# A change to a kernel

A Trainium2 kernel in Tile for eight cores. Each change is traced through the code before it is run; then its result is given, and at the end why.

## The reference

~~~python
import jax, jax.numpy as jnp
from jax import lax
import numpy as np
D_MODEL = 1024
BATCH = 1
SEQ = 2048
DEPTH = 1
DEC_BATCH = 1
DEC_SEQ = 1024
PAST_LEN = 128
MIX_WIDTH = D_MODEL
FOURIER_WIDTH = MIX_WIDTH // 2
FOURIER_GROUP_DIM = 128
FOURIER_GROUPS = FOURIER_WIDTH // FOURIER_GROUP_DIM
SGU_WIDTH = MIX_WIDTH - FOURIER_WIDTH
SGU_HEAD_DIM = 128
SGU_HEADS = SGU_WIDTH // SGU_HEAD_DIM
CHUNK = 128
IN_COLS = FOURIER_WIDTH + 2 * SGU_WIDTH
D_FF = 2816
CONV_WIDTH = 3
EPS = 1e-6
kernel_name = "fnet_gmlp_hybrid_encoder"
def _rmsnorm(x, g):
    xf = x.astype(jnp.float32)
    y = xf * lax.rsqrt(jnp.mean(xf * xf, axis=-1, keepdims=True) + EPS)
    return (y * g.astype(jnp.float32)).astype(x.dtype)
def _token_mixer(h, w_in, sgu_norm, w_spatial, b_spatial, w_out):
    b, s, _ = h.shape
    z = h @ w_in
    zf = z[..., :FOURIER_WIDTH].reshape(b, s, FOURIER_GROUPS, FOURIER_GROUP_DIM)
    f = jnp.fft.fft2(zf.astype(jnp.float32), axes=(1, 3), norm="ortho").real
    f = f.astype(h.dtype).reshape(b, s, FOURIER_WIDTH)
    zs = jax.nn.gelu(z[..., FOURIER_WIDTH:])
    u = zs[..., :SGU_WIDTH]
    v = zs[..., SGU_WIDTH:].reshape(b, s, SGU_HEADS, SGU_HEAD_DIM)
    v = _rmsnorm(v, sgu_norm)
    v = v.reshape(b, s // CHUNK, CHUNK, SGU_HEADS, SGU_HEAD_DIM)
    sv = jnp.einsum('hpq,bnqhc->bnphc', w_spatial, v) + b_spatial.T[None, None, :, :, None]
    g = u * sv.reshape(b, s, SGU_WIDTH)
    return jnp.concatenate([f, g], axis=-1) @ w_out
def _channel_mixer(h, w_up, conv_w, conv_b, w_down):
    a = h @ w_up
    ap = jnp.pad(a, ((0, 0), (1, 1), (0, 0)))
    a = ap[:, :-2] * conv_w[0] + ap[:, 1:-1] * conv_w[1] + ap[:, 2:] * conv_w[2] + conv_b
    gate, up = a[..., :D_FF], a[..., D_FF:]
    return (jax.nn.gelu(gate) * up) @ w_down
def _trunk(x, pre_mix_norm, w_in, sgu_norm, w_spatial, b_spatial, w_out, post_mix_norm,
           pre_ffn_norm, w_up, conv_w, conv_b, w_down, post_ffn_norm):
    for l in range(DEPTH):
        m = _token_mixer(_rmsnorm(x, pre_mix_norm[l]), w_in[l], sgu_norm[l],
                         w_spatial[l], b_spatial[l], w_out[l])
        x = x + _rmsnorm(m, post_mix_norm[l])
        c = _channel_mixer(_rmsnorm(x, pre_ffn_norm[l]), w_up[l], conv_w[l], conv_b[l], w_down[l])
        x = x + _rmsnorm(c, post_ffn_norm[l])
    return x
def setup_float32(seed: int = 0) -> dict:
    key = jax.random.key(0)
    ks = jax.random.split(key, 16)
    f32 = jnp.float32
    nrm = lambda k, shp, sc: jax.random.normal(k, shp, f32) * sc
    gain = lambda k, shp: 1.0 + 0.05 * jax.random.normal(k, shp, f32)
    return {
        "x_prompt": jax.random.normal(ks[0], (BATCH, SEQ, D_MODEL), f32),
        "x_sample": jax.random.normal(ks[1], (DEC_BATCH, DEC_SEQ, D_MODEL), f32),
        "pre_mix_norm": gain(ks[2], (DEPTH, D_MODEL)),
        "w_in": nrm(ks[3], (DEPTH, D_MODEL, IN_COLS), D_MODEL ** -0.5),
        "sgu_norm": gain(ks[4], (DEPTH, SGU_HEADS, SGU_HEAD_DIM)),
        "w_spatial": nrm(ks[5], (DEPTH, SGU_HEADS, CHUNK, CHUNK), CHUNK ** -0.5),
        "b_spatial": nrm(ks[6], (DEPTH, SGU_HEADS, CHUNK), 0.02),
        "w_out": nrm(ks[7], (DEPTH, MIX_WIDTH, D_MODEL), MIX_WIDTH ** -0.5),
        "post_mix_norm": gain(ks[8], (DEPTH, D_MODEL)),
        "pre_ffn_norm": gain(ks[9], (DEPTH, D_MODEL)),
        "w_up": nrm(ks[10], (DEPTH, D_MODEL, 2 * D_FF), D_MODEL ** -0.5),
        "conv_w": nrm(ks[11], (DEPTH, CONV_WIDTH, 2 * D_FF), CONV_WIDTH ** -0.5),
        "conv_b": nrm(ks[12], (DEPTH, 2 * D_FF), 0.02),
        "w_down": nrm(ks[13], (DEPTH, D_FF, D_MODEL), D_FF ** -0.5),
        "post_ffn_norm": gain(ks[14], (DEPTH, D_MODEL)),
    }
def reference_float32(x_prompt, x_sample, pre_mix_norm, w_in, sgu_norm, w_spatial, b_spatial, w_out,
              post_mix_norm, pre_ffn_norm, w_up, conv_w, conv_b, w_down, post_ffn_norm):
    y_prompt = _trunk(x_prompt, pre_mix_norm, w_in, sgu_norm, w_spatial, b_spatial, w_out,
                      post_mix_norm, pre_ffn_norm, w_up, conv_w, conv_b, w_down, post_ffn_norm)
    y_sample = _trunk(x_sample, pre_mix_norm, w_in, sgu_norm, w_spatial, b_spatial, w_out,
                      post_mix_norm, pre_ffn_norm, w_up, conv_w, conv_b, w_down, post_ffn_norm)
    return (y_prompt, y_sample)
_drawn_inputs = setup_float32
def setup_float32(seed=0):
    import zlib
    import numpy as np
    out = dict(_drawn_inputs(seed))
    spreads = {}
    factors = {'b_spatial': 4.877, 'conv_b': 3.523}
    for name, (base, spread) in spreads.items():
        noise = np.random.default_rng([zlib.crc32(name.encode()), seed]).standard_normal(out[name].shape)
        drawn = base * np.exp(spread * noise) if base else spread * noise
        out[name] = __import__('jax').numpy.asarray(drawn.astype(out[name].dtype))
    for name, factor in factors.items():
        out[name] = (out[name] * factor).astype(out[name].dtype)
    return out
def setup_inputs():
    return {k: jnp.asarray(v).astype(jnp.bfloat16) for k, v in setup_float32(0).items()}
def reference(**inputs):
    out = reference_float32(**{k: v.astype(jnp.float32) for k, v in inputs.items()})
    return jax.tree.map(lambda v: v.astype(jnp.bfloat16), out)
~~~

## The kernel

This version passes the check below. Lines that stand in the diff are not repeated here, as marked.

~~~python
import ml_dtypes
import numpy as np
import concourse.bass as bass
import concourse.tile as tile
from concourse import mybir
BF = mybir.dt.bfloat16
F32 = mybir.dt.float32
ALU = mybir.AluOpType
ACTF = mybir.ActivationFunctionType
AX = mybir.AxisListType
GROUPS = [list(range(8))]
D = 1024
FF = 2816
NT = FF // 128
EPS = 1e-6
def input_shard_spec():
    return {}
def _tables():
    c = np.arange(128)
    d = np.arange(64)
    ta = np.cos(2 * np.pi * np.outer(c, d) / 128) / np.sqrt(128)
    t64 = np.cos(np.pi * c)[:, None] / np.sqrt(128)
    tb = np.sin(2 * np.pi * np.outer(c, np.arange(1, 64)) / 128) / np.sqrt(128)
    tch = np.concatenate([ta, t64, tb], axis=1)
    out = np.zeros((8, 128, 2, 8, 257), np.float64)
    p = np.arange(128)
    for i in range(8):
        kp = 128 * i + np.arange(129)
        ks = 128 * i + np.arange(128)
        for r in range(8):
            tp = 128 * r + 1 + p
            ang = 2 * np.pi * ((tp[:, None] * kp[None, :]) % 2048) / 2048
            w = np.where(tp == 1024, 0.5, 1.0)[:, None] / np.sqrt(2048)
            out[i, :, 0, r, :129] = np.cos(ang) * w
            out[i, :, 1, r, :129] = -np.sin(ang) * w
            ts = 128 * r + p
            ang = 2 * np.pi * ((ts[:, None] * ks[None, :]) % 1024) / 1024
            out[i, :, 0, r, 129:] = np.cos(ang) / np.sqrt(1024)
# ... lines 39 to 93 stand in the diff
            in_=tab_d[bass.ds(pid, 1), :, :].rearrange("o p f -> (o p) f"),
# ... lines 95 to 108 stand in the diff
            nc.sync.dma_start(out=wo_f[p0 : p0 + 64, ct, :], in_=wo[b : b + 64, :])
            nc.sync.dma_start(out=wo_r[p0 + 1 : p0 + 64, ct, :], in_=drev[g, 1:64, :])
        nc.sync.dma_start(
            out=wo_f[0:4, 2, :], in_=wo[0:512, :].rearrange("(g d) n -> g d n", g=4)[:, 64, :]
        )
        for g, d0, n, ct, p0 in ((0, 1, 63, 2, 4), (1, 1, 61, 2, 67), (1, 62, 2, 3, 0), (2, 1, 63, 3, 2), (3, 1, 63, 3, 65)):
# ... lines 115 to 127 stand in the diff
            r = work.tile([128, 4], F32, name="rstd", tag="rstd", bufs=8)
            nc.gpsimd.tensor_tensor(r[:rows_, :n], e[:rows_, :n], nhalf[:rows_, :n], ALU.pow)
            return r
        def meansq(src, rows_=128):
            junk = work.tile([128, D], BF, name="junk", tag="junk", bufs=2)
            ms = work.tile([128, 1], F32, name="ms", tag="ms", bufs=8)
# ... lines 134 to 186 stand in the diff
            inc = cc.remote_dma_broadcast_einops(
# ... lines 188 to 194 stand in the diff
        nc.tensor.transpose(ptv[:, 4, :4], srow[:], idn[:4, :4])
# ... lines 196 to 227 stand in the diff
            for ul in range(2):
                h = 2 * up + ul
                for k in range(8):
                    nc.tensor.matmul(
                        pu[:, ul, 0:384], lhsT=w_in[:, k, 512 + h * 128 : 640 + h * 128], rhs=hT[:, k, 0:384],
                        start=(k == 0), stop=(k == 7),
                    )
                nc.scalar.activation(uT[:, h, :], pu[:, ul, 0:384], ACTF.Gelu_apprx_tanh)
        gT = epool.tile([128, 4, 384], BF, name="gT")
        for h in range(4):
            ps = small()
            for c in range(3):
# ... lines 240 to 246 stand in the diff
            )
            nc.vector.tensor_tensor(gT[:, h, :], t[:].rearrange("p c q -> p (c q)"), uT[:, h, :], ALU.mult)
        for ct in range(4):
# ... lines 250 to 331 stand in the diff
        hmid = hall[:, 1:9, :]
        with tc.collective(replica_groups=GROUPS, shared_outs=[hmid], sems=1) as cc:
            inc = cc.remote_dma_broadcast_einops(
# ... lines 335 to 411 stand in the diff
~~~

## The check

Each version is built for the chip and then run in the instruction-level simulator with its race detector on. The run must end, and the outputs must be finite and agree with the reference within bounds. A version can fail by a data race, a semaphore race, a deadlock, NaN or inf, wrong values, a read of memory that it has not written, or a refusal by the build. The simulator fills memory that was never written with NaN and refuses most reads of bytes that still belong to an earlier tile. Tile gives a tile its slot at its first write; tiles of one tag take their slots in the order in which the code first writes them, while other ready work may be reordered; a deadlock over slots is found when the kernel is built. The race detector takes semaphore waits and drains, with what follows from them, as order. Queue order serves between TensorE's matmuls and transposes, except in the row-tile case below; on another engine it does not order a compute instruction's write after an earlier compute instruction's read, whatever the distance. It also counts as data races, when nothing orders them, two engines on one PSUM bank and 32-partition quadrant, reads included; two matmuls from different row tiles of one tiling mode into one bank and quadrant; and two Pool instructions in which different Q7 cores both read or both write the same 16 partitions, the cores being counted from each operand's start partition. A wait on an engine's compute instruction covers its earlier compute instructions. Most reads of SBUF or PSUM bytes last written under another tensor's name are refused, padding included.

## Change 1, to the kernel above

~~~diff
--- before.py
+++ after.py
@@ -39,55 +39,65 @@
             out[i, :, 1, r, 129:] = -np.sin(ang) / np.sqrt(1024)
     bf = ml_dtypes.bfloat16
     return tch.astype(bf), out.reshape(8, 128, 2 * 8 * 257).astype(bf)
-CB, CS, CA = 0, 1, 2
+CS, CB, CA = 0, 1, 2
+ORDER = (CA, CB, CS)
 def kernel(tc, ins, outs):
+    with tc.manual_schedule():
+        _kernel(tc, ins, outs)
+def _kernel(tc, ins, outs):
     nc = tc.nc
     xp, xs = ins["x_prompt"], ins["x_sample"]
     tch_np, tab_np = _tables()
     tch_d = nc.inline_tensor(tch_np, name="dft_channel_table")
     tab_d = nc.inline_tensor(tab_np, name="dft_token_table")
     idn_d = nc.inline_tensor(np.eye(128).astype(ml_dtypes.bfloat16), name="identity_table")
-    pid = nc.partition_id()
     from contextlib import ExitStack
     with ExitStack() as top:
         const = top.enter_context(tc.sbuf_pool(name="const", bufs=1))
         work = top.enter_context(tc.sbuf_pool(name="work", bufs=2))
         psum = top.enter_context(tc.psum_pool(name="psum", bufs=1))
-        def big():
-            return psum.tile([128, 2, 512], F32, name="pbig", tag="big", bufs=3)
-        def small():
-            return psum.tile([128, 512], F32, name="psm", tag="sm", bufs=2)
+        wpool = top.enter_context(tc.sbuf_pool(name="wup", bufs=4))
         early = ExitStack()
         epool = early.enter_context(tc.sbuf_pool(name="early", bufs=1))
+        def big():
+            return psum.tile([128, 2, 512], F32, name="pbig", tag="big", bufs=2)
+        def small():
+            return psum.tile([128, 512], F32, name="psm", tag="sm", bufs=4)
+        def tpt():
+            return psum.tile([128, 8, 128], BF, name="tp", tag="sm", bufs=4)
+        nc.scalar.preload_act_table(ACTF.Gelu_apprx_tanh)
+        idn = const.tile([128, 128], BF, name="idn")
+        nc.scalar.dma_start(out=idn[:], in_=idn_d[:, :])
+        def bcast(eng, name, ap, n):
+            t = const.tile([128, n], BF, name=name)
+            eng.dma_start(out=t[:], in_=ap.partition_broadcast(128))
+            return t
+        g1 = bcast(nc.scalar, "g1", ins["pre_mix_norm"][0], D)
+        tch = const.tile([128, 128], BF, name="tch")
+        nc.scalar.dma_start(out=tch[:], in_=tch_d[:, :])
+        pid = nc.sync.partition_id()
+        pid_v = nc.vector.partition_id()
         x_t = [const.tile([128, D], BF, name=f"x{c}") for c in range(3)]
+        x_e = epool.tile([2, D], BF, name="x_e")
+        w_in = epool.tile([128, 8, 1536], BF, name="w_in")
+        w_in_v = ins["w_in"][0].rearrange("(k p) c -> p k c", p=128)
         nc.sync.dma_start(out=x_t[CA][:], in_=xp[0, bass.ds(pid * 128, 128), :])
         nc.sync.dma_start(out=x_t[CB][:], in_=xp[0, bass.ds((15 - pid) * 128, 128), :])
-        nc.sync.dma_start(out=x_t[CS][:], in_=xs[0, bass.ds(pid * 128, 128), :])
-        x_e = epool.tile([2, D], BF, name="x_e")
+        nc.sync.dma_start(out=w_in[:, :, 0:256], in_=w_in_v[:, :, 0:256])
         nc.sync.dma_start(out=x_e[0:1, :], in_=xp[0, bass.ds((pid + 1) * 128, 1), :])
         nc.sync.dma_start(out=x_e[1:2, :], in_=xp[0, 0:1, :])
-        def bcast(name, ap, n):
-            t = const.tile([128, n], BF, name=name)
-            nc.scalar.dma_start(out=t[:], in_=ap.partition_broadcast(128))
-            return t
-        g1 = bcast("g1", ins["pre_mix_norm"][0], D)
-        idn = const.tile([128, 128], BF, name="idn")
-        nc.scalar.dma_start(out=idn[:], in_=idn_d[:, :])
-        w_in = epool.tile([128, 8, 1536], BF, name="w_in")
-        w_in_v = ins["w_in"][0].rearrange("(k p) c -> p k c", p=128)
-        nc.sync.dma_start(out=w_in[:, :, 0:512], in_=w_in_v[:, :, 0:512])
-        tch = const.tile([128, 128], BF, name="tch")
-        nc.scalar.dma_start(out=tch[:], in_=tch_d[:, :])
+        nc.sync.dma_start(out=x_t[CS][:], in_=xs[0, bass.ds(pid * 128, 128), :])
+        nc.sync.dma_start(out=w_in[:, :, 256:512], in_=w_in_v[:, :, 256:512])
         nc.sync.dma_start(out=w_in[:, :, 1024:1536], in_=w_in_v[:, :, 1024:1536])
         nc.sync.dma_start(out=w_in[:, :, 512:1024], in_=w_in_v[:, :, 512:1024])
         wsp = epool.tile([128, 4, 128], BF, name="wsp")
-        nc.scalar.dma_start(out=wsp[:], in_=ins["w_spatial"][0].rearrange("h p q -> p h q"))
+        nc.sync.dma_start(out=wsp[:], in_=ins["w_spatial"][0].rearrange("h p q -> p h q"))
         rows = epool.tile([44, 4, 128], BF, name="rows")
-        nc.scalar.dma_start(out=rows[:, 0:3, :], in_=ins["conv_w"][0].rearrange("j (t p) -> t j p", p=128))
-        nc.scalar.dma_start(out=rows[:, 3, :], in_=ins["conv_b"][0].rearrange("(t p) -> t p", p=128))
+        nc.sync.dma_start(out=rows[:, 0:3, :], in_=ins["conv_w"][0].rearrange("j (t p) -> t j p", p=128))
+        nc.sync.dma_start(out=rows[:, 3, :], in_=ins["conv_b"][0].rearrange("(t p) -> t p", p=128))
         srow = epool.tile([4, 128], BF, name="srow")
-        nc.scalar.dma_start(out=srow[:], in_=ins["sgu_norm"][0])
-        bsp = bcast("bsp", ins["b_spatial"][0].rearrange("h p -> (h p)"), 512)
+        nc.sync.dma_start(out=srow[:], in_=ins["sgu_norm"][0])
+        bsp = bcast(nc.sync, "bsp", ins["b_spatial"][0].rearrange("h p -> (h p)"), 512)
         tab = epool.tile([128, 2, 8, 257], BF, name="tab")
         nc.sync.dma_start(
             out=tab[:].rearrange("p a r k -> p (a r k)"),
@@ -95,14 +105,15 @@
         )
         wo_g = epool.tile([128, 4, D], BF, name="wo_g")
         wo = ins["w_out"][0]
-        nc.sync.dma_start(out=wo_g[:], in_=wo[512:1024, :].rearrange("(h p) n -> p h n", p=128))
-        wo_f = epool.tile([128, 4, D], BF, name="wo_f")
-        wo_r = epool.tile([128, 4, D], BF, name="wo_r")
         drev = nc.dram_tensor("wo_rev", [4, 64, D], BF)
         nc.sync.dma_start(
             out=drev[:, 1:64, :], in_=wo[0:512, :].rearrange("(g d) n -> g d n", g=4)[:, 127:64:-1, :]
         )
-        nc.gpsimd.memset(wo_r[:], 0.0)
+        nc.sync.dma_start(out=wo_g[:], in_=wo[512:1024, :].rearrange("(h p) n -> p h n", p=128))
+        wo_f = epool.tile([128, 4, D], BF, name="wo_f")
+        wo_r = epool.tile([128, 4, D], BF, name="wo_r")
+        nc.gpsimd.memset(wo_r[:, 0:2, :], 0.0)
+        nc.gpsimd.memset(wo_r[0:4, 2, :], 0.0)
         for g in range(4):
             ct, p0 = g // 2, 64 * (g % 2)
             b = 128 * g
@@ -115,13 +126,26 @@
             b = 128 * g
             nc.sync.dma_start(out=wo_f[p0 : p0 + n, ct, :], in_=wo[b + d0 : b + d0 + n, :])
             nc.sync.dma_start(out=wo_r[p0 : p0 + n, ct, :], in_=drev[g, d0 : d0 + n, :])
-        g2 = bcast("g2", ins["post_mix_norm"][0], D)
-        g3 = bcast("g3", ins["pre_ffn_norm"][0], D)
-        g4 = bcast("g4", ins["post_ffn_norm"][0], D)
+        g2 = bcast(nc.sync, "g2", ins["post_mix_norm"][0], D)
+        g3 = bcast(nc.sync, "g3", ins["pre_ffn_norm"][0], D)
+        wup_v = ins["w_up"][0].rearrange("(k p) c -> p k c", p=128)
+        wup = {}
+        def load_up(i):
+            wg = wpool.tile([128, 8, 256], BF, name="wg", tag="wg")
+            wu = wpool.tile([128, 8, 256], BF, name="wu", tag="wu")
+            nc.sync.dma_start(out=wg[:], in_=wup_v[:, :, i * 256 : i * 256 + 256])
+            nc.sync.dma_start(out=wu[:], in_=wup_v[:, :, FF + i * 256 : FF + i * 256 + 256])
+            wup[i] = (wg, wu)
+        for i in range(4):
+            load_up(i)
+        g4 = bcast(nc.sync, "g4", ins["post_ffn_norm"][0], D)
         nhalf = const.tile([128, 4], F32, name="nhalf")
         nc.gpsimd.memset(nhalf[:], -0.5)
         ones = const.tile([1, 129], BF, name="ones")
         nc.gpsimd.memset(ones[:], 1.0 / np.sqrt(2048.0))
+        hall = const.tile([128, 10, 48], BF, name="hall")
+        nc.vector.memset(hall[:, 0, :], 0.0)
+        nc.vector.memset(hall[:, 9, :], 0.0)
         def rstd_of(ms, rows_=128, n=1):
             e = work.tile([128, 4], F32, name="mse", tag="mse", bufs=4)
             nc.vector.tensor_scalar(e[:rows_, :n], ms, EPS, None, op0=ALU.add)
@@ -134,53 +158,79 @@
             nc.scalar.activation(junk[:rows_, :], src, ACTF.Square, scale=1.0 / 32.0, accum_out=ms[:rows_, :])
             return ms
         hT = epool.tile([128, 8, 386], BF, name="hT")
-        for c, src, n, col in (
-            (CA, x_t[CA], 128, 256),
-            (CB, x_t[CB], 128, 0),
-            (None, x_e, 2, 384),
-            (CS, x_t[CS], 128, 128),
-        ):
-            ms = meansq(src[:n, :], n)
+        def norm1(src, n, on_dve=False):
+            xg = work.tile([128, D], BF, name="xg", tag="xg", bufs=2)
+            if on_dve:
+                junk = work.tile([128, D], BF, name="junk", tag="junk", bufs=2)
+                ms = work.tile([128, 1], F32, name="ms", tag="ms", bufs=8)
+                nc.vector.scalar_tensor_tensor(
+                    junk[:n, :], src[:n, :], 1.0 / 1024.0, src[:n, :], ALU.mult, ALU.mult, accum_out=ms[:n, :]
+                )
+            else:
+                ms = meansq(src[:n, :], n)
+            nc.vector.tensor_tensor(xg[:n, :], src[:n, :], g1[:n, :], ALU.mult)
+            return xg, ms
+        def norm2(xg, ms, n, col, dst):
             r = rstd_of(ms[:n, :], n)
             h = work.tile([128, D], BF, name="h", tag="h", bufs=2)
-            nc.vector.scalar_tensor_tensor(h[:n, :], src[:n, :], r[:n, 0:1], g1[:n, :], ALU.mult, ALU.mult)
-            tp = psum.tile([128, 8, 128], BF, name="tp", tag="sm", bufs=2)
+            nc.vector.tensor_scalar(h[:n, :], xg[:n, :], r[:n, 0:1], None, op0=ALU.mult)
+            tp = tpt()
             for k in range(8):
                 nc.tensor.transpose(tp[:, k, :n], h[:n, k * 128 : (k + 1) * 128], idn[:n, :n])
-            nc.scalar.copy(hT[:, :, col : col + n], tp[:, :, :n])
+            nc.scalar.copy(dst[:, 0:4, col : col + n], tp[:, 0:4, :n])
+            nc.vector.tensor_copy(dst[:, 4:8, col : col + n], tp[:, 4:8, :n])
+        nA = norm1(x_t[CA], 128)
+        nB = norm1(x_t[CB], 128)
+        norm2(*nA, 128, 256, hT)
+        nE = norm1(x_e, 2, on_dve=True)
+        norm2(*nB, 128, 128, hT)
+        norm2(*nE, 2, 384, hT)
+        nS = norm1(x_t[CS], 128)
         zE = epool.tile([128, 4, 128], BF, name="zE")
         zO = epool.tile([128, 4, 128], BF, name="zO")
-        zS = epool.tile([128, 4, 129], BF, name="zS")
+        zS = epool.tile([128, 4, 128], BF, name="zS")
+        z0 = epool.tile([128, 4, 1], BF, name="z0")
         for gp in range(2):
             pz = big()
             for gl in range(2):
                 g = 2 * gp + gl
                 for k in range(8):
                     nc.tensor.matmul(
-                        pz[:, gl, 0:386], lhsT=w_in[:, k, g * 128 : (g + 1) * 128], rhs=hT[:, k, :],
+                        pz[:, gl, 0:258], lhsT=w_in[:, k, g * 128 : (g + 1) * 128], rhs=hT[:, k, 128:386],
                         start=(k == 0), stop=(k == 7),
                     )
                 rev = work.tile([128, 128], F32, name="rev", tag="rev", bufs=2)
                 nc.scalar.copy(rev[:], pz[:, gl, 127::-1])
-                nc.vector.tensor_tensor(zE[:, g, :], pz[:, gl, 257:385], rev[:], ALU.add)
-                nc.vector.tensor_tensor(zO[:, g, :], pz[:, gl, 257:385], rev[:], ALU.subtract)
-                nc.scalar.copy(zS[:, g, 0:128], pz[:, gl, 128:256])
-                nc.scalar.copy(zS[:, g, 128:129], pz[:, gl, 385:386])
+                nc.scalar.copy(z0[:, g, :], pz[:, gl, 257:258])
+                nc.vector.tensor_tensor(zE[:, g, :], pz[:, gl, 129:257], rev[:], ALU.add)
+                nc.vector.tensor_tensor(zO[:, g, :], pz[:, gl, 129:257], rev[:], ALU.subtract)
+            if gp == 0:
+                norm2(*nS, 128, 0, hT)
+        pzs = small()
+        for g in range(4):
+            for k in range(8):
+                nc.tensor.matmul(
+                    pzs[:, g * 128 : g * 128 + 128], lhsT=w_in[:, k, g * 128 : (g + 1) * 128], rhs=hT[:, k, 0:128],
+                    start=(k == 0), stop=(k == 7),
+                )
+        nc.scalar.copy(zS[:].rearrange("p g t -> p (g t)"), pzs[:])
         ymine = epool.tile([128, 2, 512], BF, name="ymine")
         y0 = epool.tile([1, 260], BF, name="y0")
-        py = big()
-        py0 = small()
+        def chan(py, se, so):
+            for g in range(4):
+                nc.tensor.matmul(py[:, 64 * g : 64 * g + 64], lhsT=se[:, g, :], rhs=tch[:, 0:64], start=True, stop=True)
+                nc.tensor.matmul(py[:, 256 + g : 257 + g], lhsT=se[:, g, :], rhs=tch[:, 64:65], start=True, stop=True)
+                nc.tensor.matmul(
+                    py[:, 260 + 63 * g : 323 + 63 * g], lhsT=so[:, g, :], rhs=tch[:, 65:128], start=True, stop=True
+                )
+        pyp, pys, py0 = small(), small(), small()
+        chan(pyp, zE, zO)
+        nc.vector.tensor_copy(ymine[:, 0, :], pyp[:])
         for g in range(4):
-            for half, se, so in ((0, zE[:, g, :], zO[:, g, :]), (1, zS[:, g, 0:128], zS[:, g, 0:128])):
-                nc.tensor.matmul(py[:, half, 64 * g : 64 * g + 64], lhsT=se, rhs=tch[:, 0:64], start=True, stop=True)
-                nc.tensor.matmul(py[:, half, 256 + g : 257 + g], lhsT=se, rhs=tch[:, 64:65], start=True, stop=True)
-                nc.tensor.matmul(
-                    py[:, half, 260 + 63 * g : 323 + 63 * g], lhsT=so, rhs=tch[:, 65:128], start=True, stop=True
-                )
-            nc.tensor.matmul(py0[0:1, 64 * g : 64 * g + 64], lhsT=zS[:, g, 128:129], rhs=tch[:, 0:64], start=True, stop=True)
-            nc.tensor.matmul(py0[0:1, 256 + g : 257 + g], lhsT=zS[:, g, 128:129], rhs=tch[:, 64:65], start=True, stop=True)
-        nc.scalar.copy(ymine[:, 0, :], py[:, 0, :])
-        nc.vector.tensor_copy(ymine[:, 1, :], py[:, 1, :])
+            nc.tensor.matmul(py0[0:1, 64 * g : 64 * g + 64], lhsT=z0[:, g, :], rhs=tch[:, 0:64], start=True, stop=True)
+            nc.tensor.matmul(py0[0:1, 256 + g : 257 + g], lhsT=z0[:, g, :], rhs=tch[:, 64:65], start=True, stop=True)
+        chan(pys, zS, zS)
+        nc.scalar.copy(ymine[:, 1, :], pys[:])
         nc.vector.tensor_copy(y0[:], py0[0:1, 0:260])
         yall = epool.tile([128, 8, 1024], BF, name="yall")
         with tc.collective(replica_groups=GROUPS, shared_outs=[yall[:]], sems=1) as cc:
@@ -188,7 +238,36 @@
                 yall[:], ymine[:].rearrange("p a f -> p (a f)"), remote_sem=cc.sems[0], repeat="R p f -> S p R f"
             )
             cc.wait_inc(cc.sems[0], inc, acquire=[yall[:]])
-        ptv = psum.tile([128, 8, 128], BF, name="ptv", tag="sm", bufs=2)
+        vn = []
+        def v_norm1(c, pv):
+            v = work.tile([128, 512], BF, name="v", tag="v", bufs=3)
+            nc.scalar.activation(v[:], pv[:], ACTF.Gelu_apprx_tanh)
+            sq = work.tile([128, 4, 128], BF, name="sq", tag="sq", bufs=2)
+            v4 = v[:].rearrange("p (h c) -> p h c", h=4)
+            nc.vector.tensor_tensor(sq[:], v4, v4, ALU.mult)
+            ms4 = work.tile([128, 4], F32, name="ms4", tag="ms4", bufs=2)
+            nc.vector.tensor_reduce(ms4[:], sq[:], AX.X, ALU.add)
+            m4 = work.tile([128, 4], F32, name="m4", tag="m4", bufs=3)
+            nc.vector.tensor_scalar(m4[:], ms4[:], 1.0 / 128.0, EPS, op0=ALU.mult, op1=ALU.add)
+            r = work.tile([128, 4], F32, name="rstd4", tag="rstd4", bufs=3)
+            nc.gpsimd.tensor_tensor(r[:], m4[:], nhalf[:], ALU.pow)
+            return v4, r
+        def v_norm2(c, v4, r):
+            vnc = epool.tile([128, 4, 128], BF, name=f"vn{c}")
+            nc.vector.tensor_tensor(vnc[:], v4, r[:].unsqueeze(2).to_broadcast([128, 4, 128]), ALU.mult)
+            vn.append(vnc)
+        vs = []
+        for c in range(3):
+            pv = small()
+            for k in range(8):
+                nc.tensor.matmul(
+                    pv[:], lhsT=hT[:, k, c * 128 : (c + 1) * 128], rhs=w_in[:, k, 1024:1536],
+                    start=(k == 0), stop=(k == 7),
+                )
+            vs.append(v_norm1(c, pv))
+            if c:
+                v_norm2(c - 1, *vs[c - 1])
+        ptv = tpt()
         cw = const.tile([128, 4, 44], F32, name="cw")
         for j in range(4):
             nc.tensor.transpose(ptv[:, j, :44], rows[:, j, :], idn[:44, :44])
@@ -196,32 +275,12 @@
         nc.vector.tensor_copy(cw[:], ptv[:, 0:4, :44])
         sg = const.tile([128, 4], F32, name="sg")
         nc.vector.tensor_copy(sg[:], ptv[:, 4, :4])
-        ptw = psum.tile([128, 8, 128], BF, name="ptw", tag="sm", bufs=2)
+        ptw = tpt()
         wspT = epool.tile([128, 4, 128], BF, name="wspT")
         for h in range(4):
             nc.tensor.transpose(ptw[:, h, :], wsp[:, h, :], idn[:])
         nc.vector.tensor_copy(wspT[:], ptw[:, 0:4, :])
-        vn = []
-        for c in range(3):
-            pv = small()
-            for k in range(8):
-                nc.tensor.matmul(
-                    pv[:], lhsT=hT[:, k, c * 128 : (c + 1) * 128], rhs=w_in[:, k, 1024:1536],
-                    start=(k == 0), stop=(k == 7),
-                )
-            v = work.tile([128, 512], BF, name="v", tag="v", bufs=2)
-            nc.scalar.activation(v[:], pv[:], ACTF.Gelu_apprx_tanh)
-            sq = work.tile([128, 4, 128], BF, name="sq", tag="sq", bufs=2)
-            v4 = v[:].rearrange("p (h c) -> p h c", h=4)
-            nc.vector.tensor_tensor(sq[:], v4, v4, ALU.mult)
-            ms4 = work.tile([128, 4], F32, name="ms4", tag="ms4", bufs=2)
-            nc.vector.tensor_reduce(ms4[:], sq[:], AX.X, ALU.add)
-            m4 = work.tile([128, 4], F32, name="m4", tag="m4", bufs=2)
-            nc.vector.tensor_scalar(m4[:], ms4[:], 1.0 / 128.0, None, op0=ALU.mult)
-            r = rstd_of(m4[:], 128, 4)
-            vnc = epool.tile([128, 4, 128], BF, name=f"vn{c}")
-            nc.vector.tensor_tensor(vnc[:], v4, r[:].unsqueeze(2).to_broadcast([128, 4, 128]), ALU.mult)
-            vn.append(vnc)
+        v_norm2(2, *vs[2])
         uT = epool.tile([128, 4, 384], BF, name="uT")
         for up in range(2):
             pu = big()
@@ -240,7 +299,7 @@
                 nc.tensor.matmul(
                     ps[:, c * 128 : (c + 1) * 128], lhsT=vn[c][:, h, :], rhs=wspT[:, h, :], start=True, stop=True
                 )
-            t = work.tile([128, 3, 128], F32, name="svt", tag="svt", bufs=2)
+            t = work.tile([128, 3, 128], BF, name="svt", tag="svt", bufs=2)
             nc.vector.scalar_tensor_tensor(
                 t[:], ps[:, 0:384].rearrange("p (c q) -> p c q", c=3), sg[:, h : h + 1],
                 bsp[:, h * 128 : (h + 1) * 128].unsqueeze(1).to_broadcast([128, 3, 128]), ALU.mult, ALU.add,
@@ -250,82 +309,154 @@
             nc.gpsimd.tensor_tensor(
                 wo_f[:, ct, :], wo_f[:, ct, :], wo_r[:, ct, :], ALU.add if ct < 2 else ALU.subtract
             )
-        pm = []
-        for c in range(3):
-            m = big()
+        fT = epool.tile([128, 4, 384], BF, name="fT")
+        def token_transform():
+            for ct in (0, 1, 3, 2):
+                pf = small()
+                cols = slice(ct * 128, ct * 128 + 128)
+                cs = 0 if ct < 2 else 1
+                for r in range(8):
+                    nc.tensor.matmul(
+                        pf[:, 0:129], lhsT=yall[:, r, cols], rhs=tab[:, cs, r, 0:129],
+                        start=(r == 0), stop=(r == 7 and ct >= 2),
+                    )
+                if ct < 2:
+                    nc.tensor.matmul(pf[:, 0:129], lhsT=y0[:, cols], rhs=ones[:], start=False, stop=True)
+                for r in range(8):
+                    nc.tensor.matmul(
+                        pf[:, 129:257], lhsT=yall[:, r, 512 + ct * 128 : 640 + ct * 128], rhs=tab[:, cs, r, 129:257],
+                        start=(r == 0), stop=(r == 7),
+                    )
+                nc.scalar.copy(fT[:, ct, CA * 128 : CA * 128 + 128], pf[:, 0:128])
+                nc.vector.tensor_scalar(
+                    fT[:, ct, CB * 128 : CB * 128 + 128], pf[:, 128:0:-1], 1.0 if ct < 2 else -1.0, None, op0=ALU.mult
+                )
+                nc.scalar.copy(fT[:, ct, CS * 128 : CS * 128 + 128], pf[:, 129:257])
+            p64 = small()
+            for r in range(8):
+                nc.tensor.matmul(
+                    p64[0:4, 0:129], lhsT=yall[:, r, 256:260], rhs=tab[:, 0, r, 0:129], start=(r == 0), stop=False
+                )
+            nc.tensor.matmul(p64[0:4, 0:129], lhsT=y0[:, 256:260], rhs=ones[:], start=False, stop=True)
+            for r in range(8):
+                nc.tensor.matmul(
+                    p64[0:4, 129:257], lhsT=yall[:, r, 768:772], rhs=tab[:, 0, r, 129:257],
+                    start=(r == 0), stop=(r == 7),
+                )
+            nc.scalar.copy(fT[0:4, 2, CA * 128 : CA * 128 + 128], p64[0:4, 0:128])
+            nc.vector.tensor_copy(fT[0:4, 2, CB * 128 : CB * 128 + 128], p64[0:4, 128:0:-1])
+            nc.scalar.copy(fT[0:4, 2, CS * 128 : CS * 128 + 128], p64[0:4, 129:257])
+        h2T = const.tile([128, 8, 3, 130], BF, name="h2T")
+        x2 = {}
+        pm = {}
+        def out_g(c):
+            pm[c] = big()
             for half in range(2):
                 for h in range(4):
                     nc.tensor.matmul(
-                        m[:, half, :], lhsT=gT[:, h, c * 128 : (c + 1) * 128],
+                        pm[c][:, half, :], lhsT=gT[:, h, c * 128 : (c + 1) * 128],
                         rhs=wo_g[:, h, half * 512 : half * 512 + 512], start=(h == 0), stop=False,
                     )
-            pm.append(m)
-        fT = epool.tile([128, 4, 384], BF, name="fT")
-        p64 = None
-        for ct in (0, 1, 3, 2):
-            pf = small()
-            cols = slice(ct * 128, ct * 128 + 128)
-            cs = 0 if ct < 2 else 1
-            for r in range(8):
-                nc.tensor.matmul(
-                    pf[:, 0:129], lhsT=yall[:, r, cols], rhs=tab[:, cs, r, 0:129],
-                    start=(r == 0), stop=(r == 7 and ct >= 2),
-                )
-            if ct < 2:
-                nc.tensor.matmul(pf[:, 0:129], lhsT=y0[:, cols], rhs=ones[:], start=False, stop=True)
-            for r in range(8):
-                nc.tensor.matmul(
-                    pf[:, 129:257], lhsT=yall[:, r, 512 + ct * 128 : 640 + ct * 128], rhs=tab[:, cs, r, 129:257],
-                    start=(r == 0), stop=(r == 7),
-                )
-            if ct == 2:
-                p64 = small()
-                for r in range(8):
-                    nc.tensor.matmul(
-                        p64[0:4, 0:129], lhsT=yall[:, r, 256:260], rhs=tab[:, 0, r, 0:129], start=(r == 0), stop=False
-                    )
-                nc.tensor.matmul(p64[0:4, 0:129], lhsT=y0[:, 256:260], rhs=ones[:], start=False, stop=True)
-                for r in range(8):
-                    nc.tensor.matmul(
-                        p64[0:4, 129:257], lhsT=yall[:, r, 768:772], rhs=tab[:, 0, r, 129:257],
-                        start=(r == 0), stop=(r == 7),
-                    )
-            nc.scalar.copy(fT[:, ct, 128:256], pf[:, 129:257])
-            nc.scalar.copy(fT[:, ct, 256:384], pf[:, 0:128])
-            nc.vector.tensor_scalar(fT[:, ct, 0:128], pf[:, 128:0:-1], 1.0 if ct < 2 else -1.0, None, op0=ALU.mult)
-            if ct == 2:
-                nc.scalar.copy(fT[0:4, ct, 128:256], p64[0:4, 129:257])
-                nc.scalar.copy(fT[0:4, ct, 256:384], p64[0:4, 0:128])
-                nc.vector.tensor_copy(fT[0:4, ct, 0:128], p64[0:4, 128:0:-1])
-        h2T = const.tile([128, 8, 3, 130], BF, name="h2T")
-        x2 = []
-        for c in range(3):
-            m = pm[c]
+        def out_f(c):
             for half in range(2):
                 for ct in range(4):
                     nc.tensor.matmul(
-                        m[:, half, :], lhsT=fT[:, ct, c * 128 : (c + 1) * 128],
+                        pm[c][:, half, :], lhsT=fT[:, ct, c * 128 : (c + 1) * 128],
                         rhs=wo_f[:, ct, half * 512 : half * 512 + 512], start=False, stop=(ct == 3),
                     )
-            mf = m[:].rearrange("p a f -> p (a f)")
-            r = rstd_of(meansq(mf)[:])
-            t = work.tile([128, D], F32, name="mt", tag="mt", bufs=2)
-            nc.vector.scalar_tensor_tensor(t[:], mf, r[:, 0:1], g2[:], ALU.mult, ALU.mult)
-            xx = const.tile([128, D], F32, name=f"x2_{c}")
-            nc.vector.tensor_tensor(xx[:], t[:], x_t[c][:], ALU.add)
-            x2.append(xx)
-            r2 = rstd_of(meansq(xx[:])[:])
+        def chain(c):
+            mf = pm[c][:].rearrange("p a f -> p (a f)")
+            ms = meansq(mf)
+            t = work.tile([128, D], BF, name="mt", tag="mt", bufs=2)
+            nc.vector.tensor_tensor(t[:], mf, g2[:], ALU.mult)
+            r = rstd_of(ms[:])
+            xx = const.tile([128, D], BF, name=f"x2_{c}")
+            nc.vector.scalar_tensor_tensor(xx[:], t[:], r[:, 0:1], x_t[c][:], ALU.mult, ALU.add)
+            x2[c] = xx
+            ms = meansq(xx[:])
+            xg = work.tile([128, D], BF, name="xg", tag="xg", bufs=2)
+            nc.vector.tensor_tensor(xg[:], xx[:], g3[:], ALU.mult)
+            r2 = rstd_of(ms[:])
             h = work.tile([128, D], BF, name="h", tag="h", bufs=2)
-            nc.vector.scalar_tensor_tensor(h[:], xx[:], r2[:, 0:1], g3[:], ALU.mult, ALU.mult)
-            tp = psum.tile([128, 8, 128], BF, name="tp", tag="sm", bufs=2)
+            nc.vector.tensor_scalar(h[:], xg[:], r2[:, 0:1], None, op0=ALU.mult)
+            return h
+        def tpose(c, h):
+            tp = tpt()
             for k in range(8):
                 nc.tensor.transpose(tp[:, k, :], h[:, k * 128 : (k + 1) * 128], idn[:])
-            nc.scalar.copy(h2T[:, :, c, 1:129], tp[:])
+            nc.scalar.copy(h2T[:, 0:4, c, 1:129], tp[:, 0:4, :])
+            nc.vector.tensor_copy(h2T[:, 4:8, c, 1:129], tp[:, 4:8, :])
+        actT = None
+        pairs = {}
+        def new_pair(t, use_big):
+            if use_big:
+                b = big()
+                pairs[t] = (b[:, 0, 0:390], b[:, 1, 0:390])
+            else:
+                pairs[t] = (small()[:, 0:390], small()[:, 0:390])
+        def up_mm(t, s, out, rhs):
+            wt = wup[t // 2][s]
+            tl = t % 2
+            for k in range(8):
+                nc.tensor.matmul(
+                    out, lhsT=wt[:, k, tl * 128 : tl * 128 + 128], rhs=rhs(k), start=(k == 0), stop=(k == 7)
+                )
+        def up_chunk(t, c):
+            for s in range(2):
+                up_mm(t, s, pairs[t][s][:, c * 130 + 1 : c * 130 + 129], lambda k: h2T[:, k, c, 1:129])
+        def up_halo(t):
+            for s in range(2):
+                o = pairs[t][s].rearrange("p (c f) -> p c f", c=3)[:, :, 0:130:129]
+                up_mm(t, s, o, lambda k: h2T[:, k, :, 0:130:129])
+        def up_all(t):
+            for s in range(2):
+                up_mm(t, s, pairs[t][s], lambda k: h2T[:, k, :, :].rearrange("p c f -> p (c f)"))
+        def conv(t):
+            res = []
+            for s in range(2):
+                a3 = pairs[t][s].rearrange("p (c f) -> p c f", c=3)
+                j = s * NT + t
+                t1 = work.tile([128, 3, 128], F32, name="t1", tag="t1", bufs=3)
+                nc.scalar.activation(
+                    t1[:], a3[:, :, 1:129], ACTF.Identity, bias=cw[:, 3, j : j + 1], scale=cw[:, 1, j : j + 1]
+                )
+                t2 = work.tile([128, 3, 128], F32, name="t2", tag="t2", bufs=3)
+                nc.vector.scalar_tensor_tensor(t2[:], a3[:, :, 0:128], cw[:, 0, j : j + 1], t1[:], ALU.mult, ALU.add)
+                t3 = work.tile([128, 384], BF, name="t3", tag="t3", bufs=4)
+                nc.vector.scalar_tensor_tensor(
+                    t3[:].rearrange("p (c f) -> p c f", c=3), a3[:, :, 2:130], cw[:, 2, j : j + 1], t2[:],
+                    ALU.mult, ALU.add,
+                )
+                res.append(t3)
+            gl = work.tile([128, 384], BF, name="gl", tag="gl", bufs=3)
+            nc.scalar.activation(gl[:], res[0][:], ACTF.Gelu_apprx_tanh)
+            nc.gpsimd.tensor_tensor(actT[:, t, :], gl[:], res[1][:], ALU.mult)
+        c1, c2, c3 = ORDER
+        out_g(c1)
+        token_transform()
+        out_f(c1)
+        ch1 = chain(c1)
+        out_g(c2)
+        out_f(c2)
+        ch2 = chain(c2)
+        out_g(c3)
+        out_f(c3)
+        tpose(c1, ch1)
+        ch3 = chain(c3)
+        new_pair(0, False)
+        up_chunk(0, c1)
+        new_pair(1, True)
+        up_chunk(1, c1)
+        new_pair(2, True)
+        up_chunk(2, c1)
+        tpose(c2, ch2)
+        for t in range(3):
+            up_chunk(t, c2)
+        tpose(c3, ch3)
+        for t in range(3):
+            up_chunk(t, c3)
         halo = const.tile([128, 8, 3, 2], BF, name="halo")
         nc.vector.tensor_copy(halo[:], h2T[:, :, :, 1:129:127])
-        hall = const.tile([128, 10, 48], BF, name="hall")
-        nc.vector.memset(hall[:, 0, :], 0.0)
-        nc.vector.memset(hall[:, 9, :], 0.0)
         h9 = hall[:, 9, :].rearrange("p (k c e) -> p k c e", k=8, c=3)
         nc.vector.tensor_copy(h9[:, :, CA, 0:1], halo[:, :, CB, 0:1])
         nc.vector.tensor_copy(h9[:, :, CB, 1:2], halo[:, :, CA, 1:2])
@@ -335,77 +466,71 @@
                 hmid, halo[:].rearrange("p k c e -> p (k c e)"), remote_sem=cc.sems[0], repeat="R p f -> S p R f"
             )
             cc.wait_inc(cc.sems[0], inc, acquire=[hmid])
-        left = hall[:, bass.ds(pid, 1), :].rearrange("p o (k c e) -> p (o k) c e", k=8, c=3)
-        right = hall[:, bass.ds(pid + 2, 1), :].rearrange("p o (k c e) -> p (o k) c e", k=8, c=3)
-        nc.vector.tensor_copy(h2T[:, :, CS : CA + 1, 0], left[:, :, CS : CA + 1, 1])
+        left = hall[:, bass.ds(pid_v, 1), :].rearrange("p o (k c e) -> p (o k) c e", k=8, c=3)
+        right = hall[:, bass.ds(pid_v + 2, 1), :].rearrange("p o (k c e) -> p (o k) c e", k=8, c=3)
+        for c in (CS, CA):
+            nc.vector.tensor_copy(h2T[:, :, c, 0:1], left[:, :, c, 1:2])
+            nc.vector.tensor_copy(h2T[:, :, c, 129:130], right[:, :, c, 0:1])
         nc.vector.tensor_copy(h2T[:, :, CB, 129:130], left[:, :, CB, 0:1])
-        nc.vector.tensor_copy(h2T[:, :, CS : CA + 1, 129], right[:, :, CS : CA + 1, 0])
         nc.vector.tensor_copy(h2T[:, :, CB, 0:1], right[:, :, CB, 1:2])
         early.close()
-        late = top.enter_context(tc.sbuf_pool(name="late", bufs=1, reuse_waits="tile"))
-        wdn = late.tile([128, NT, D], BF, name="wdn")
+        late = ExitStack()
+        lpool = late.enter_context(tc.sbuf_pool(name="late", bufs=1, reuse_waits="tile"))
+        wdn = lpool.tile([128, NT, D], BF, name="wdn")
         wdn_v = ins["w_down"][0].rearrange("(t p) n -> p t n", p=128)
-        wup_v = ins["w_up"][0].rearrange("(k p) c -> p k c", p=128)
-        actT = late.tile([128, NT, 384], BF, name="actT")
-        for tp_ in range(NT // 2):
-            wg = late.tile([128, 8, 256], BF, name="wg", tag="wg", bufs=4)
-            wu = late.tile([128, 8, 256], BF, name="wu", tag="wu", bufs=4)
-            nc.sync.dma_start(out=wg[:], in_=wup_v[:, :, tp_ * 256 : tp_ * 256 + 256])
-            nc.sync.dma_start(out=wu[:], in_=wup_v[:, :, FF + tp_ * 256 : FF + tp_ * 256 + 256])
-            nc.sync.dma_start(out=wdn[:, 2 * tp_ : 2 * tp_ + 2, :], in_=wdn_v[:, 2 * tp_ : 2 * tp_ + 2, :])
-            for tl in range(2):
-                t = 2 * tp_ + tl
-                pa = big()
-                res = []
-                for s, wt in ((0, wg), (1, wu)):
-                    for k in range(8):
-                        nc.tensor.matmul(
-                            pa[:, s, 0:390], lhsT=wt[:, k, tl * 128 : tl * 128 + 128],
-                            rhs=h2T[:, k, :, :].rearrange("p c f -> p (c f)"), start=(k == 0), stop=(k == 7),
-                        )
-                    a3 = pa[:, s, 0:390].rearrange("p (c f) -> p c f", c=3)
-                    j = s * NT + t
-                    t1 = work.tile([128, 3, 128], F32, name="t1", tag="t1", bufs=3)
-                    nc.scalar.activation(
-                        t1[:], a3[:, :, 1:129], ACTF.Identity, bias=cw[:, 3, j : j + 1], scale=cw[:, 1, j : j + 1]
-                    )
-                    t2 = work.tile([128, 3, 128], F32, name="t2", tag="t2", bufs=3)
-                    nc.vector.scalar_tensor_tensor(
-                        t2[:], a3[:, :, 0:128], cw[:, 0, j : j + 1], t1[:], ALU.mult, ALU.add
-                    )
-                    t3 = work.tile([128, 384], BF, name="t3", tag="t3", bufs=4)
-                    nc.vector.scalar_tensor_tensor(
-                        t3[:].rearrange("p (c f) -> p c f", c=3), a3[:, :, 2:130], cw[:, 2, j : j + 1], t2[:],
-                        ALU.mult, ALU.add,
-                    )
-                    res.append(t3)
-                gl = work.tile([128, 384], BF, name="gl", tag="gl", bufs=3)
-                nc.scalar.activation(gl[:], res[0][:], ACTF.Gelu_apprx_tanh)
-                nc.gpsimd.tensor_tensor(actT[:, t, :], gl[:], res[1][:], ALU.mult)
-        outv = {}
-        for c in (CB, CA, CS):
+        actT = lpool.tile([128, NT, 384], BF, name="actT")
+        new_pair(3, False)
+        for c in ORDER:
+            up_chunk(3, c)
+        for t in range(4):
+            up_halo(t)
+            conv(t)
+        for t in range(4, NT):
+            if t % 2 == 0:
+                i = t // 2 + 2
+                if i < NT // 2:
+                    load_up(i)
+                i = t // 2 - 2
+                if i < 9:
+                    nc.sync.dma_start(out=wdn[:, 2 * i : 2 * i + 2, :], in_=wdn_v[:, 2 * i : 2 * i + 2, :])
+                if i == 8:
+                    nc.sync.dma_start(out=wdn[:, 18:22, :], in_=wdn_v[:, 18:22, :])
+            new_pair(t, t % 2 == 0)
+            up_all(t)
+            conv(t)
+        for n, c in enumerate(ORDER):
             pd = big()
+            cg = work.tile([128, D], BF, name="mt", tag="mt", bufs=2)
+            ms2 = work.tile([128, 2], F32, name="ms2", tag="ms2", bufs=2)
             for half in range(2):
+                hs = slice(half * 512, half * 512 + 512)
                 for t in range(NT):
                     nc.tensor.matmul(
-                        pd[:, half, :], lhsT=actT[:, t, c * 128 : (c + 1) * 128],
-                        rhs=wdn[:, t, half * 512 : half * 512 + 512], start=(t == 0), stop=(t == NT - 1),
-                    )
-            pf = pd[:].rearrange("p a f -> p (a f)")
-            r = rstd_of(meansq(pf)[:])
-            t = work.tile([128, D], F32, name="mt", tag="mt", bufs=2)
-            nc.vector.scalar_tensor_tensor(t[:], pf, r[:, 0:1], g4[:], ALU.mult, ALU.mult)
+                        pd[:, half, :], lhsT=actT[:, t, c * 128 : (c + 1) * 128], rhs=wdn[:, t, hs],
+                        start=(t == 0), stop=(t == NT - 1),
+                    )
+                junk = work.tile([128, D], BF, name="junk", tag="junk", bufs=2)
+                nc.scalar.activation(
+                    junk[:, 0:512], pd[:, half, :], ACTF.Square, scale=1.0 / 32.0, accum_out=ms2[:, half : half + 1]
+                )
+                nc.vector.tensor_tensor(cg[:, hs], pd[:, half, :], g4[:, hs], ALU.mult)
+            e = work.tile([128, 4], F32, name="mse", tag="mse", bufs=4)
+            nc.vector.scalar_tensor_tensor(e[:, 0:1], ms2[:, 0:1], EPS, ms2[:, 1:2], ALU.add, ALU.add)
+            r = work.tile([128, 4], F32, name="rstd", tag="rstd", bufs=8)
+            nc.gpsimd.tensor_tensor(r[:, 0:1], e[:, 0:1], nhalf[:, 0:1], ALU.pow)
             yt = work.tile([128, D], BF, name="yt", tag="yt", bufs=3)
-            nc.vector.tensor_tensor(yt[:], t[:], x2[c][:], ALU.add)
-            yo = late.tile([128, 8, D], BF, name="yo", tag="yo", bufs=2)
+            for half in range(2):
+                hs = slice(half * 512, half * 512 + 512)
+                nc.vector.scalar_tensor_tensor(yt[:, hs], cg[:, hs], r[:, 0:1], x2[c][:, hs], ALU.mult, ALU.add)
+            yo = lpool.tile([128, 8, D], BF, name="yo", tag="yo", bufs=2)
             with tc.collective(replica_groups=GROUPS, shared_outs=[yo[:]], sems=1) as cc:
                 inc = cc.remote_dma_broadcast_einops(yo[:], yt[:], remote_sem=cc.sems[0], repeat="R p f -> S p R f")
                 cc.wait_inc(cc.sems[0], inc, acquire=[yo[:]])
-            for r in range(8):
-                if c == CS:
-                    o = outs[1][0, 128 * r : 128 * r + 128, :]
-                elif c == CA:
-                    o = outs[0][0, 128 * r : 128 * r + 128, :]
-                else:
-                    o = outs[0][0, 128 * (15 - r) : 128 * (15 - r) + 128, :]
-                nc.sync.dma_start(out=o, in_=yo[:, r, :])
+            if c == CS:
+                nc.sync.dma_start(out=outs[1][0].rearrange("(r p) f -> p r f", p=128), in_=yo[:])
+            elif c == CA:
+                nc.sync.dma_start(out=outs[0][0, 0:1024, :].rearrange("(r p) f -> p r f", p=128), in_=yo[:])
+            else:
+                for r in range(8):
+                    nc.sync.dma_start(out=outs[0][0, 128 * (15 - r) : 128 * (15 - r) + 128, :], in_=yo[:, r, :])
+        late.close()
~~~

### Trace

**Step 1. The hunks, in order.**
- Head: indices become `CS, CB, CA = 0, 1, 2`, `ORDER` is added, and `_kernel` runs under `tc.manual_schedule()`. `pid` is split into a sync and a vector value, and a pool `wup` opens below `early`. PSUM tag `big` goes from 3 to 2 bufs and `sm` from 2 to 4. Loads are reordered.
- `wo_r` memset shrinks to `[:, 0:2, :]` and `[0:4, 2, :]`. `load_up(0..3)` is issued early, and the `hall` memsets move up.
- Norms split into `norm1`/`norm2`, with new columns in `hT`. `pz` is 258 wide; `pzs`, `z0` and `chan` are new.
- The v path moves and is split.
- Token transform, `out_g`, `out_f`, `chain`, `tpose`, and up-projection by chunk, then halo.
- Late pool: `wg`/`wu` leave it. The final norm is by halves, and outputs use fewer DMAs.

**Step 2. SBUF space.** The sum is close, so it is done in bytes per partition.
- const: idn 256, four gains 8192, tch 256, x 6144, bsp 1024, nhalf 16, ones 258, hall 960, cw 704, sg 16, h2T 6240, x2 in BF 6144, halo 96. That is 30306.
- work: junk, xg, h and mt at 4096 each, rev 1024, v 3072, sq 2048, svt 1536, t1 and t2 4608 each, t3 3072, gl 2304, yt 6144, small ones 368. That is 45168.
- wup: 8 × 4096 = 32768.
- early: w_in 24576, x_e 2048, wsp, rows and srow 2304, tab 8224, wo_* 24576, hT 6176, zE, zO, zS and z0 3080, ymine and y0 2568, yall 16384, vn 3072, wspT 1024, uT, gT and fT 9216. That is 103248.

The total is 211490. Rounding each tile to 32 bytes adds about 700, giving about 212200. The Trainium skill's SBUF page gives about 208 KiB usable, about 212,800 bytes. It fits with about 600 bytes left; this margin is a real risk but not a failure. The late pool (45056 + 16896 + 32768 = 94720) is below the early pool it replaces.

**Step 3. PSUM space and the slots of `big`.** Two bufs of two banks plus four of one make exactly 8 banks. First writes run pz, pz, pu, pu, pm[2], pm[1], pm[0], pair 1, pair 2, pair 4. pm[0] is the third pm; it needs pm[2], whose last read is in `chain(c1)`, emitted before `out_g(c3)`. Pair 1 needs pm[1], released by `chain(c2)`. Pair 2 needs pm[0], and `ch3 = chain(c3)` precedes `new_pair(0, False)`. Pair 4 comes after `conv(1)`. No cycle.

**Step 4. The slots of `sm`.** Does pair 3 starve? First writes near there: tp(c1), pair 0a, 0b, tp(c2), tp(c3), pair 3a, 3b. Pair 0 is held until `conv(0)`, which follows `up_chunk(3, c)`. Under a strict rotation 3a would fall on 0a and block, but slots come from a free pool. At 3a, pair 0 holds two slots and tp(c2) and tp(c3) have had their copies to `h2T` emitted, so two slots are free for 3a and 3b. Pair 5 then takes pair 0's slots and pair 7 takes pair 3's. It builds under that rule.

**Step 5. Accumulation bits.** `out_g` has `start=(h == 0)` and `stop=False`; `out_f` adds with `start=False`. For c1 the token transform runs between, but only in `sm` banks, so the set bits in pm[2] survive. `up_chunk(0, 2)` finishes k=0..7 before any other start in that bank. Later starts from other chunks and from `up_halo` clear bits of the whole bank, but by the PSUM page not the data, and finished columns get no further accumulation. Chunk columns c*130+1..c*130+128 and halo columns 0 and 129 of each c together fill all 390. `pzs`, `pf` and `p64` also close each group before the next starts.

**Step 6. Columns of `hT` and `pz`.** `norm2` writes S at 0, B at 128, A at 256, E at 384. `rhs=hT[:, k, 128:386]` gives B at 0..127, A at 128..255, e0 at 256, e1 at 257. `rev` reads 127..0, which is B reversed. `zE` reads 129..256, A shifted by one plus token (pid+1)*128. `z0` reads 257, token 0. S is written after gp 0 and first read by `pzs`. Thus every column has a writer.

`fT` uses `CA * 128`, `CB * 128` and `CS * 128`, matching the renumbering; `hT[:, k, c * 128 ...]` matches it too.

**Step 7. `wo_r` after the smaller memset.** ct 0 and 1 are zeroed, then rows 1..63 and 65..127 are loaded. ct 2: rows 0..3 zeroed, loads at 4..66 and 67..127. ct 3: 0..1, 2..64, 65..127. Every row read by the Pool add is written. All Pool operands start at partition 0.

**Step 8. Shared PSUM banks across engines.** `norm2` and `tpose` read one `tp` bank from ScalarE and VectorE; `pz` is read by both too, as is `pd`. These are pairs inside one tensor, which Tile orders by bank. In `pd`, PE fills half 1 while half 0 is read; those are different banks. `pairs` from `small()` are separate tiles.

**Step 9. Work tiles in order.** `xg` has 2 bufs: A, B, then E after `norm2(*nA...)`, then S after B. `v` has 3 bufs, `m4` and `rstd4` 3, and `v_norm2(2)` comes before any use of `vn[2]`. In `chain`, `xg` and `h` for c3 come after `tpose(c1, ch1)`, so the third `h` finds the first released.

**Step 10. Halo.** `hall` rows 0 and 9 are zeroed, and row 9 is patched after `halo`. Left of CA is row pid, element 1; right is row pid+2, element 0. CB is mirrored. Core 7's CA right edge is its own CB first token, and CB's left edge its own CA last token. These copies run on VectorE with `pid_v`; sync DMAs use the sync `pid`. `up_halo` reads them after the copies.

**Step 11. Weights.** At t=4 `load_up(4)` needs pair index 0, last used by `up_halo(1)`, already emitted. t=6 needs index 1, last used by t=3. The last is `load_up(10)` at t=16. `wdn` gets 2i..2i+1 for i=0..8, then 18:22; all 22 tiles are loaded.

**Step 12. Norm arithmetic.** The E row uses `1.0 / 1024.0` times src squared, summed into an fp32 `accum_out`; this gives the mean. `m4` adds EPS before the pow. The final `e` is ms2[0] + EPS + ms2[1], with scale (1/32)². `x2`, `mt` and `svt` become bf16; each rounding is of bf16 size, as the output's own is.

`yo` has two slots; the third collective needs the first's output DMA, issued earlier on sync. The collective's own line is unchanged.

**Step 13. Weighing.** No fault was followed to a failure. The riskiest new access is the first write of pair 3 in `sm`, closed by the copies in `tpose` that free two slots before `new_pair(3, False)`. The SBUF margin and the DVE `accum_out` follow. The forecast is a pass.

Verdict before the run: it passes the check (chance of passing: 73 in 100).

### Result

The version passed the check.

## Why change 1 passed

A near version gave wrong values:

~~~text
AssertionError: relative error 3.069736e-01 > 2e-2
assert 0.3069736146676368 < 0.02
~~~

From that version to this one:

~~~diff
--- before.py
+++ after.py
@@ -113,4 +113,6 @@
         wo_f = epool.tile([128, 4, D], BF, name="wo_f")
         wo_r = epool.tile([128, 4, D], BF, name="wo_r")
+        nc.gpsimd.memset(wo_r[:, 0:2, :], 0.0)
+        nc.gpsimd.memset(wo_r[0:4, 2, :], 0.0)
         for g in range(4):
             ct, p0 = g // 2, 64 * (g % 2)
@@ -142,6 +144,4 @@
         ones = const.tile([1, 129], BF, name="ones")
         nc.gpsimd.memset(ones[:], 1.0 / np.sqrt(2048.0))
-        nc.gpsimd.memset(wo_r[:, 0:2, :], 0.0)
-        nc.gpsimd.memset(wo_r[0:4, 2, :], 0.0)
         hall = const.tile([128, 10, 48], BF, name="hall")
         nc.vector.memset(hall[:, 0, :], 0.0)
~~~

`wo_r` needs zeros only where no DMA lands, but the first memset also covers rows that DMAs load, so it must come before those loads. This version has `nc.gpsimd.memset(wo_r[:, 0:2, :], 0.0)` above the loop that issues `out=wo_r[p0 + 1 : p0 + 64, ct, :], in_=drev[g, 1:64, :]`. Tile tracks write-after-write in the order in which the code writes the accesses, so each load lands on zeroed rows: 1..63 and 65..127 of ct 0 and 1 hold reversed weights, and rows 0 and 64 stay zero.

The near version differs only in having the same two memsets below, after `ones`. Ordered after the loads, the first one wipes all 4 × 63 = 252 loaded rows of ct 0 and 1. Then the Pool op with `ALU.add if ct < 2 else ALU.subtract` adds zeros to `wo_f`, and the cosine half of the Fourier projection loses its mirrored channels. Everything stays finite and ordered, so only the comparison reports it: `0.3069736146676368 < 0.02` fails. The message names no line; the two moved memsets are the whole difference.

The second memset is harmless in either place, because ct 2 loads start at row 4 and ct 3 covers 0..127. The deciding rule, that the last write in code order wins, comes from the code and Tile's dependency tracking. The kernel before the change was protected by its full `nc.gpsimd.memset(wo_r[:], 0.0)`, also ahead of the loads.

On a chip. No chip run of this version is shown, and a pass in the simulator leaves that open.

The trace in hindsight. The forecast was right. Step 7 decided it: "ct 0 and 1 are zeroed, then rows 1..63 and 65..127 are loaded" states both the coverage and the order that the near version broke. Step 13 named a PSUM slot as the riskiest place instead.

The space total in step 2 recounts to 211490 bytes, about 212200 with padding, against about 212,800.

The pass settles, for build and simulator, the thin space margin, the slot question in step 4, which leaned on a free pool, and the legality of the VectorE `accum_out`. Step 12 left the third use of `yo`, the first to reuse a slot, partly on "The collective's own line is unchanged", an argument from unchanged code; the pass settles it for this run only.

To carry over. When a memset that supplies zeros around partial loads is narrowed or moved, check that it still stands before those loads in the code, and that every row read afterwards is either loaded or zeroed. A tool that orders writes by code order will faithfully carry out a zeroing put too late.
